# Modulated transformer layers with spatial gating, squared MLPs and stick-breaking attention

A Trainium2 kernel in raw Bass, and a series of changes to it. Each change is traced through the code, then its result is given.

Each engine runs its own instruction stream, with static loops and a few `Fori` loops, and named semaphores order every exchange between engines. SP loads weight tiles and spills tensors to DRAM; ACT cuts high parts and applies table functions, DVE cuts low parts and evacuates PSUM, Pool forms products and masks, and PE multiplies the split operands in three matmuls. SBUF is laid out by hand, so many tensors share bytes at different phases and a semaphore count must separate their uses. Sixteen modulation columns and the first normalisation come first, then the spatial-gating block, the first MLP and the key, query and value projections, then a head loop that overlaps the scores of one head with the weighting of the previous one.

## The inputs

The reference program's inputs, by name, type and shape:

~~~text
x: float32 [1, 1024, 1024]
c: float32 [1, 1024]
mod_w: float32 [2, 1024, 6144]
mod_b: float32 [2, 6144]
norm_g: float32 [2, 2, 1024]
mlp_w_up: float32 [2, 1024, 4096]
mlp_w_down: float32 [2, 4096, 1024]
a_w_in: float32 [1, 1024, 4096]
a_v_norm_g: float32 [1, 2048]
a_w_spatial: float32 [1, 8, 128, 128]
a_b_spatial: float32 [1, 8, 128]
a_w_out: float32 [1, 2048, 1024]
kv_mod_w: float32 [1024, 2048]
kv_mod_b: float32 [2048]
kv_norm_g: float32 [1024]
kv_w: float32 [1024, 2048]
k_norm_g: float32 [64]
b_w_q: float32 [1, 1024, 1024]
q_norm_g: float32 [1, 64]
b_w_out: float32 [1, 1024, 1024]
~~~

## The kernel

This version passes the check below. Parts that the changes do not touch are left out, as marked.

~~~python
import numpy as np
from contextlib import ExitStack
import concourse.bass as bass
from concourse import mybir
F32 = mybir.dt.float32
F32R = mybir.dt.float32r
ACT = mybir.ActivationFunctionType
ALU = mybir.AluOpType
AX = mybir.AxisListType
P = 128
D = 1024
S = 1024
KT = D // P
HALF = S // 2
W = 2 * D
GROUPS = 8
CHUNK = 128
NCHUNK = S // CHUNK
CT = W // P
FF = 4 * D
HEADS = 16
HD = D // HEADS
EPS = 1e-6
RING = 4
AHEAD = 3
T_V = 0
T_U = T_V + W // P
T_G = T_U + W // P
T_M0 = T_G + W // P
T_KV_V = T_M0 + 2 * (FF // P)
T_K = T_KV_V + D // P
T_Q = T_K + D // P
T_O = T_Q + D // P
T_M1 = T_O + D // P
TILES = T_M1 + 2 * (FF // P)
(SH1A, SC1A, G1A, SH2A, SC2A, G2A, SHKV, SCKV, SH1B, SC1B, G1B, SH2B, SC2B, G2B) = range(0, 14 * KT, KT)
MODS = 14 * KT
MOD_FIRST = 2 * KT
NORMS = ((SH1A, SC1A), (SH2A, SC2A), (SHKV, SCKV), (SH1B, SC1B), (SH2B, SC2B))
U_V = 0
U_SP = U_V + W // P // 2 * NCHUNK
U_U = U_SP + 2 * NCHUNK
U_G = U_U + W // P // 2 * NCHUNK
U_M0 = U_G + 4 + 3 * 12 + 8
U_KV_V = U_M0 + 8 * 12
U_K = U_KV_V + 4 * NCHUNK
U_Q = U_K + KT
U_O = U_Q + KT
U_M1 = U_O + KT
def gate_unit(q, j):
    return U_G + 4 + 12 * q + (3 if q < 3 else 2) * j
def turn_unit(q, j):
    return U_G + j if q == 0 else gate_unit(q - 1, j) + 2
# ... lines 54 to 71 left out
def freed(u):
    return u - (U_U - 3)
STRIP = [sum((KT - j) * P for j in range(b)) for b in range(KT + 1)]
STRIPS = [7, 6, 5, 4, 0, 1, 2, 3]
PIECES = [(k, part, min((KT - b) * P - part * HALF, HALF)) for k, b in enumerate(STRIPS)
          for part in range(1 if b >= 4 else 2)]
GROUP = [(g, j) for g in (1, 0) for j in range(KT - 1, 4 * g - 1, -1)]
STEPS = len(GROUP)
POOL_SHARES, DVE_SHARES = [0, 1, 2, 3, 4, 6], [5, 7]
assert len(PIECES) == STEPS
def shared(h, k):
    if k in POOL_SHARES:
        return "a_ok_pool", h * len(POOL_SHARES) + POOL_SHARES.index(k) + 1
    return "a_ok_dve", h * len(DVE_SHARES) + DVE_SHARES.index(k) + 1
class Count:
    def __init__(self, c, s=0, i=None):
        self.c, self.s, self.i = c, (s if i is not None else 0), i
    def __add__(self, n):
        return Count(self.c + n, self.s, self.i)
    def __sub__(self, n):
        return self + (-n)
    def __mul__(self, n):
        return Count(self.c * n, self.s * n, self.i)
    def __floordiv__(self, n):
        assert self.s % n == 0
        return Count(self.c // n, self.s // n, self.i)
    def __mod__(self, n):
        assert self.s % n == 0
        return self.c % n
    @property
    def v(self):
        if self.i is None or self.s == 0:
            return self.c
        return self.i * self.s + self.c
def build(nc, xT, cT, wt, modw, modb, ng, vg, qkg, spw, spb, out):
    with ExitStack() as ctx:
# ... lines 108 to 116 left out
        sem = {n: ctx.enter_context(nc.semaphore(n)) for n in sem_names}
        base = -(-nc.sbuf_base // 32) * 32
        def at(name, shape, dt, off):
            return nc.alloc_sbuf_tensor_at(name, shape, dt, offset=base + off)
        KB = 1024
        RX, RB, RH, RR, RW, RC = 0, 32 * KB, 96 * KB, 160 * KB, 192 * KB, 200 * KB
        X = at("X", [P, KT, S], F32, RX)
        H_HI = at("H_HI", [P, KT, S], F32R, RH)
        H_LO = at("H_LO", [P, KT, S], F32R, RH + 32 * KB)
        W_HI = at("W_HI", [P, 8, RING * P], F32R, RR)
        W_LO = at("W_LO", [P, 8, RING * P], F32R, RR + 16 * KB)
        RAW = at("RAW", [P, 2, 1024], F32, RW)
        MODRAW = at("MODRAW", [P, 8, P], F32, RC)
        co = [RC + 4 * KB]
        def small(name, cols):
            t = at(name, [P, cols], F32, co[0])
            co[0] += -(-cols * 4 // 32) * 32
            return t
        MODACC = small("MODACC", 2 * P)
        ONES = small("ONES", P)
        MODV = small("MODV", MODS)
        MODB = small("MODB", MODS)
        NG = small("NG", 5 * KT)
        GS = small("GS", 5 * KT)
        QKG = small("QKG", 2)
        CC = small("CC", KT)
        BS = small("BS", GROUPS)
        IDENT = small("IDENT", P)
        EPSC = small("EPSC", 1)
        ROOT = small("ROOT", 3)
        SS = small("SS", KT)
        RSTDV = small("RSTDV", KT)
        assert co[0] <= 212800, co[0]
        RS = at("RS", [P, S], F32, RB + 12 * KB)
        TT = at("TT", [P, 4, HALF], F32, RB + 4 * KB)
        HF = at("HF", [P, 4, HALF], F32, RB + 16 * KB)
        SUMSQ = at("SUMSQ", [P, S], F32, RB)
        SQ = at("SQ", [P, 2, S], F32, RB + 24 * KB)
        V = at("V", [P, NCHUNK, W], F32, RB)
        UZ_HI = [at(f"UZ_HI{e}", [P, 4, S], F32R, RH + 32 * KB * e) for e in range(2)]
        UZ_LO = [at(f"UZ_LO{e}", [P, 4, S], F32R, RH + 32 * KB * e + 16 * KB) for e in range(2)]
        HID_HI = [at(f"HID_HI{e}", [P, 4, S], F32R, RB + 32 * KB * e) for e in range(2)]
        HID_LO = [at(f"HID_LO{e}", [P, 4, S], F32R, RB + 32 * KB * e + 16 * KB) for e in range(2)]
        MOD0 = at("MOD0", [P, MOD_FIRST, 8, P], F32, RH)
        WS_HI = at("WS_HI", [P, GROUPS, CHUNK], F32R, RX)
        WS_LO = at("WS_LO", [P, GROUPS, CHUNK], F32R, RX + 4 * KB)
        VC_HI = at("VC_HI", [P, 3, W // 2], F32R, RX + 8 * KB)
        VC_LO = at("VC_LO", [P, 3, W // 2], F32R, RX + 20 * KB)
        GBC = at("GBC", [P, W], F32, RX + 24 * KB)
        VSQ = at("VSQ", [P, 2, 2 * P], F32, RX + 8 * KB)
        VSS = at("VSS", [P, NCHUNK, W // P // 2], F32, RX + 10 * KB)
        WS_RAW = at("WS_RAW", [P, GROUPS, CHUNK], F32, RX + 16 * KB)
        KSQ = at("KSQ", [P, S], F32, RB + 32 * KB)
        KRAW = at("KRAW", [P, 2, S], F32, RB + 36 * KB)
        KN = at("KN", [P, S], F32, RB + 44 * KB)
        KOUT = at("KOUT", [P, 2, S], F32R, RB + 48 * KB)
        VST = at("VST", [P, 2, 4, 2 * HD], F32R, RB + 56 * KB)
        BLK = at("BLK", [P, P], F32, RB + 60 * KB)
        QK = at("QK", [P, 4, S], F32R, RX)
        A = at("A", [P, 2, STRIP[KT]], F32, RH)
        KEEP = at("KEEP", [P, 4, S + 8], F32, RH + 36 * KB)
        VH = at("VH", [P, 2, NCHUNK, 2 * HD], F32R, RH + 36 * KB + 4 * (S + 8) * 4)
        AT_HI = at("AT_HI", [P, 3, HALF], F32R, RX + 16 * KB)
        AT_LO = at("AT_LO", [P, 3, HALF], F32R, RX + 22 * KB)
        OSUM = at("OSUM", [P, HALF], F32, RX + 28 * KB)
        SUMSQ3 = at("SUMSQ3", [P, S], F32, RH)
        SQ3 = at("SQ3", [P, 2, S], F32, RH + 4 * KB)
        OT_HI = at("OT_HI", [P, KT, S], F32R, RB)
        OT_LO = at("OT_LO", [P, KT, S], F32R, RB + 32 * KB)
        PS = ctx.enter_context(nc.psum_tensor("PS", [P, 8, HALF], F32))
        STAT = PS[:, 4:6, :]
        MODPS = PS[:, 6, 0:MODS]
        def acc(slot):
            return PS[:, 2 * slot:2 * slot + 2, :]
        def flat(ap):
            return ap.rearrange("p a b -> p (a b)")
        XD = nc.dram_tensor("x_scratch", [P, KT, S], F32).ap()
        VD = nc.dram_tensor("v_scratch", [HEADS, NCHUNK, P, 2 * HD], F32).ap()
        QKD = nc.dram_tensor("qk_scratch", [KT, P, 4, S], F32).ap()
        def raw_view(n):
            return RAW[:, n % 2, :].rearrange("p (k c) -> p k c", k=8)
        def ring_view(t, n):
            s = n % RING
            return t[:, :, s * P:(s + 1) * P]
        def read_before(n):
            a = unit_at(n.c - RING + 1)
            return Count(a, unit_at(n.c + n.s - RING + 1) - a, n.i) if n.i is not None else Count(a)
        def load_raw(sp, n):
            if n.i is not None or n.c >= 2:
                sp.wait_ge(sem["w_lo"], (n - 1).v)
            sp.dma_start(RAW[:, n % 2, :], wt[n.v]).then_inc(sem[f"raw_in{n % 2}"], 16)
        def load_mod(sp, j):
            if j.i is not None or j.c >= 1:
                sp.wait_ge(sem["mod_red"], (j + MOD_FIRST).v)
            sp.dma_start(MODRAW[:], modw[(j + MOD_FIRST).v]).then_inc(sem["mod_in"], 16)
        def cut_hi(act, n):
            act.wait_ge(sem[f"raw_in{n % 2}"], ((n // 2) * 16 + 16).v)
            if n.i is not None or n.c >= RING:
                act.wait_ge(sem["acc_full"], read_before(n).v)
            act.activation(ring_view(W_HI, n), raw_view(n), ACT.Copy).then_inc(sem["w_hi"], 1)
        def cut_lo(dve, n):
            dve.wait_ge(sem["w_hi"], (n + 1).v)
            dve.tensor_tensor(ring_view(W_LO, n), raw_view(n), ring_view(W_HI, n).bitcast(F32),
                              ALU.subtract).then_inc(sem["w_lo"], 1)
        def mod_reduce(dve, j):
            dve.wait_ge(sem["mod_mul"], (j + 1).v)
            dve.wait_ge(sem["mod_mm"], (j + MOD_FIRST - 1).v)
            dve.tensor_reduce(MODACC[:, (j % 2) * P:(j % 2 + 1) * P], MODRAW[:].rearrange("p k c -> p c k"),
                              AX.X, ALU.add).then_inc(sem["mod_red"], 1)
        def mod_mm(pe, j):
            m = j + MOD_FIRST
            pe.wait_ge(sem["mod_red"], (m + 1).v)
            pe.matmul(PS[:, 6, bass.ds(m.v, 1)], MODACC[:, (j % 2) * P:(j % 2 + 1) * P], ONES[:, 0:1],
                      start=True, stop=True).then_inc(sem["mod_mm"], 1)
        block = ctx.enter_context(nc.Block())
        @block.sync
        def _(sp):
            for dst, src in ((CC, cT), (MODB, modb), (NG, ng), (BS, spb), (QKG, qkg)):
                sp.dma_start(dst[:], src).then_inc(sem["small_in"], 16)
            def load_m0(a):
                sp.dma_start(MOD0[:, 2 * a:2 * a + 2, :, :],
                             modw[2 * a:2 * a + 2].rearrange("m p k c -> p m k c")).then_inc(sem[f"m0_in{a}"], 16)
# ... lines 239 to 254 left out
            def v_tiles(i, js):
                for j in js:
                    n = Count(T_V + j, 4, i)
                    load_raw(sp, n + 5)
                    load_mod(sp, n - T_V + 1)
# ... lines 260 to 282 left out
            for u in range(4 * NCHUNK):
                pair, chunk = divmod(u, NCHUNK)
                if chunk in (1, 7):
                    load_raw(sp, Count(T_KV_V + 2 * pair + (chunk == 7) + 5))
                sp.wait_ge(sem["acc_free"], freed(U_KV_V + u))
                sp.dma_start(VD[4 * pair:4 * pair + 4, chunk].rearrange("h p d -> p h d"),
                             VST[:, chunk % 2, :, :].bitcast(F32)).then_inc(sem[f"vs_out{chunk % 2}"], 16)
            def load_v(h, par):
                sp.dma_start(VH[:, par, :, :].bitcast(F32), VD[h.v].rearrange("c p d -> p c d")
                             ).then_inc(sem[f"v_in{par}"], 16)
            for kind, t0, c0 in ((1, T_K, 0), (0, T_Q, KT)):
                for j in range(KT):
                    load_raw(sp, Count(t0 + j + 5))
                    if c0 + j == 2 * KT - 1:
                        for b in range(2):
                            sp.wait_ge(sem[f"vs_out{b}"], 16 * 2 * NCHUNK)
                        sp.wait_ge(sem["acc_full"], U_O)
                        for par in range(2):
                            load_v(Count(par), par)
                    sp.wait_ge(sem["kq_lo"], c0 + j + 1)
                    sp.dma_start(QKD[j, :, 2 * kind:2 * kind + 2, :], KOUT[:].bitcast(F32)).then_inc(sem["kq_out"], 16)
                    if kind == 0 and j == 1:
                        sp.wait_ge(sem["kq_out"], 16 * (KT + 1))
                        sp.wait_ge(sem["x_spilled"], 16)
                        sp.wait_ge(sem["t_mul"], 16 * 4)
                        for par in range(2):
                            sp.dma_start(QK[64 * par:64 * par + 64, :, :].bitcast(F32),
                                         QKD[0, 64 * par:64 * par + 64]).then_inc(sem[f"qk_in{par}"], 16)
            sp.wait_ge(sem["kq_out"], 16 * 2 * KT)
            with sp.Fori(0, 7) as i:
                for par in range(2):
                    h = Count(par, 2, i)
                    sp.wait_ge(sem["z_full"], ((h + 1) * STEPS).v)
                    sp.dma_start(QK[64 * par:64 * par + 64, :, :].bitcast(F32), QKD[Count(1, 1, i).v, 64 * par:64 * par + 64]
                                 ).then_inc(sem[f"qk_in{par}"], 16)
                    sp.wait_ge(sem["av_done"], ((h + 1) * STEPS).v)
# ... lines 319 to 335 left out
        def _(pool):
            pool.memset(ONES[:], 1.0).then_inc(sem["consts"], 1)
            pool.memset(EPSC[:], EPS).then_inc(sem["consts"], 1)
            pool.memset(IDENT[:], 0.0).then_inc(sem["ident_ok"], 1)
            pool.wait_ge(sem["ident_ok"], 1)
            pool.affine_select(out=IDENT[:], in_=IDENT[:], compare_op=ALU.not_equal, fill=1.0, base=0,
                               pattern=[[-1, P]], channel_multiplier=1).then_inc(sem["ident_ok"], 1)
            cb = CC[:].unsqueeze(2).to_broadcast([P, 8, P])
            pool.wait_ge(sem["small_in"], 80)
            for m in range(MOD_FIRST):
                if m not in (0, MOD_FIRST - 1):
                    pool.wait_ge(sem[f"m0_in{m // 2}"], 16)
                    pool.tensor_tensor(MOD0[:, m], MOD0[:, m], cb, ALU.mult).then_inc(sem["m0_mul_pool"], 1)
            def mod_products(first, stop):
                with pool.Fori(first, stop) as i:
                    j = Count(0, 1, i)
                    pool.wait_ge(sem["mod_in"], ((j + 1) * 16).v)
                    pool.tensor_tensor(MODRAW[:], MODRAW[:], cb, ALU.mult).then_inc(sem["mod_mul"], 1)
            def scale_x(r, s):
                for i in range(16):
# ... lines 356 to 361 left out
                    sl = slice(n * HALF, (n + 1) * HALF)
                    pool.tensor_tensor(TT[:, i % 4, :], X[:, k, sl], RS[:, sl], ALU.mult).then_inc(sem["t_mul"], 1)
            scale_x(0, 0)
            pool.wait_ge(sem["spw_in"], 16)
# ... lines 366 to 377 left out
            scale_x(3, 2)
            pool.wait_ge(sem["acc_full"], U_O)
            pool.memset(KEEP[:, :, 0:1], 1.0).then_inc(sem["ident_ok"], 1)
            def mask(h, par, k):
# ... lines 382 to 398 left out
            def head(h, par):
                for k in range(KT):
                    mask(h, par, k)
                    if k - 1 in POOL_SHARES:
                        share(h, par, k - 1)
# ... lines 404 to 410 left out
        def _(act):
# ... lines 412 to 418 left out
            def load_root(i):
                act.activation(ROOT[:, i:i + 1], EPSC[:, 0:1], ACT.Sqrt)
# ... lines 421 to 425 left out
            def modulate(r):
                sh, _ = NORMS[r]
                for i in range(16):
                    n, k, b = i // 8, i % 8, 16 * r + i
                    g, s0 = GS[:, KT * r + k:KT * r + k + 1], MODV[:, sh + k:sh + k + 1]
                    act.wait_ge(sem["t_mul"], b + 1)
                    act.activation(H_HI[:, k, n * HALF:(n + 1) * HALF], TT[:, i % 4, :], ACT.Identity,
                                   bias=s0, scale=g).then_inc(sem["h_hi"], 1)
# ... lines 434 to 495 left out
            def uz_cut(q, j):
                u = turn_unit(q, j)
                act.wait_ge(sem["acc_full"], u + 1)
                act.activation(UZ_HI[q % 2][:, j, :], flat(acc(u % 2)), ACT.Copy).then_inc(sem["uz_hi"], 1)
# ... lines 500 to 515 left out
            def up(n, hx, u, e, cut):
                for j in range(4):
# ... lines 518 to 520 left out
                    p = acc((u + j) % 2)
                    act.activation(HID_HI[e][:, j, :], flat(p), ACT.Square).then_inc(sem["hid_hi"], 1)
                    act.activation(p, p, ACT.Square).then_inc(sem["hid_hi"], 1)
            def down(n, stat=None, u=0):
# ... lines 525 to 547 left out
            for u in range(4 * NCHUNK):
                pair, chunk = divmod(u, NCHUNK)
                if chunk == 0:
                    cut_hi(act, Count(T_KV_V + 2 * pair + AHEAD))
                act.wait_ge(sem["acc_full"], U_KV_V + u + 1)
                if u >= 2:
                    act.wait_ge(sem[f"vs_out{u % 2}"], 16 * (u // 2))
                src = acc(u % 2)[:, 0, 0:2 * P].rearrange("p (h d) -> p h d", h=4)
                act.activation(VST[:, u % 2, :, 0:HD], src, ACT.Copy).then_inc(sem["vs_hi"], 1)
                if chunk == NCHUNK - 1:
                    cut_hi(act, Count(T_KV_V + 2 * pair + AHEAD + 1))
            def kq_square(c, u):
                act.wait_ge(sem["acc_full"], u + 1)
                if c:
                    act.wait_ge(sem["kq_full"], 2 * c)
                act.activation(KSQ[:], flat(acc(u % 2)), ACT.Square).then_inc(sem["kq_sq"], 1)
            def kq_root(c):
                act.wait_ge(sem["kq_full"], 2 * c + 2)
                act.activation(STAT, STAT, ACT.Sqrt, bias=EPSC[:, 0:1], scale=1.0 / HD).then_inc(sem["kq_sqrt"], 1)
            def kq_hi(c):
                act.wait_ge(sem["kq_norm"], c + 1)
                if c:
                    act.wait_ge(sem["kq_out"], 16 * c)
                act.activation(KOUT[:, 0, :], KN[:], ACT.Copy).then_inc(sem["kq_hi"], 1)
            def kq(c0, t0, u0):
                for j in range(KT):
                    if j:
                        kq_square(c0 + j - 1, u0 + j - 1)
                    cut_hi(act, Count(t0 + j + AHEAD))
                    if c0 + j:
                        kq_root(c0 + j - 1)
                        kq_hi(c0 + j - 1)
                kq_square(c0 + KT - 1, u0 + KT - 1)
            kq(0, T_K, U_K)
            act.wait_ge(sem["mod_vec"], 9)
            act.wait_ge(sem["acc_full"], U_K + KT)
            modulate(3)
            kq(KT, T_Q, U_Q)
            kq_root(2 * KT - 1)
            def sig(h, par, s, first):
                k, part, w = PIECES[s]
                n, b = h * STEPS + s, STRIPS[k]
                z = PS[:, s % 3, 0:w]
                act.wait_ge(sem["z_full"], (n + 1).v)
                if not first:
                    act.wait_ge(sem["at_full"], ((h - 1) * STEPS).v)
                c = STRIP[b] + part * HALF
                act.activation(A[:, par, c:c + w], z, ACT.Sigmoid, scale=HD ** -0.5).then_inc(sem["beta_ok"], 1)
                if not (first and par == 0 and k < 4):
                    made, n = shared(h, k - 4) if k >= 4 else shared(h - 1, k + 4)
                    act.wait_ge(sem[made], n.v)
                c = 1 + part * HALF
                act.activation(KEEP[:, k % 4, c:c + w], z, ACT.Sigmoid, scale=-HD ** -0.5
                               ).then_inc(sem["keep_ok"], 1)
            def at_cut(h, s, first):
# ... lines 603 to 606 left out
                if not (first and s < 3):
                    act.wait_ge(sem["av_done"], (n - 2).v)
                act.activation(AT_HI[:, s % 3, 0:w], PS[:, 3 + s % 3, 0:w], ACT.Copy).then_inc(sem["at_hi"], 1)
            def o_copy(h, par, g, first):
                n = h * 2 + (1 - g)
                act.wait_ge(sem["av_done"], (h * STEPS + (STEPS, 4)[g]).v)
                if not (first and g == 1):
                    act.wait_ge(sem["o_lo"], n.v)
                act.activation(OSUM[0:HD, :], PS[HD:P, 6 + g, :], ACT.Copy).then_inc(sem["o_bot"], 1)
            def o_cut(h, par, g, pair):
                n = h * 2 + (1 - g)
                r = slice(HD * par, HD * par + HD)
                act.wait_ge(sem["o_sum"], (n + 1).v)
                act.activation(OT_HI[r, bass.ds(pair.v, 1), g * HALF:(g + 1) * HALF],
                               OSUM[r, :].unsqueeze(1), ACT.Copy).then_inc(sem["o_hi"], 1)
            def both(h1, p1, h2, p2, pair2, pair0, first1, first2):
                for s in range(STEPS):
                    if s < STEPS - 2 and h2 is not None:
                        at_cut(h2, s + 2, first2)
                    elif s >= STEPS - 2 and h1 is not None:
                        at_cut(h1, s + 2 - STEPS, h2 is None)
                    if pair0 is not None and s == 1:
                        o_copy(h2 - 1, 1 - p2, 0, False)
                    if pair0 is not None and s == 2:
                        o_cut(h2 - 1, 1 - p2, 0, pair0)
                    if h2 is not None and s == 5:
                        o_copy(h2, p2, 1, first2)
                    if h2 is not None and s == 6:
                        o_cut(h2, p2, 1, pair2)
                    if h1 is not None:
                        sig(h1, p1, s, first1)
                    if h2 is None and s == 9:
                        kq_hi(2 * KT - 1)
            act.wait_ge(sem["acc_full"], U_O)
            both(Count(0), 0, None, 0, None, None, True, False)
            both(Count(1), 1, Count(0), 0, Count(0), None, True, True)
            with act.Fori(0, 7) as i:
                both(Count(2, 2, i), 0, Count(1, 2, i), 1, Count(0, 1, i), Count(0, 1, i), False, False)
                both(Count(3, 2, i), 1, Count(2, 2, i), 0, Count(1, 1, i), Count(0, 1, i), False, False)
# ... lines 646 to 658 left out
        def _(dve):
            cb = CC[:].unsqueeze(2).to_broadcast([P, 8, P])
            dve.sem_inc(sem["acc_free"], 2)
            def reciprocal(s, q):
                dve.wait_ge(sem["rs_sqrt"], 2 * s + q // 2 + 1)
                c = (q % 2) * (HALF // 2)
                dve.reciprocal(RS[:, q * (HALF // 2):(q + 1) * (HALF // 2)], STAT[:, q // 2, c:c + HALF // 2]
                               ).then_inc(sem["rs_done"], 1)
            dve.wait_ge(sem["small_in"], 80)
            for m in range(MOD_FIRST):
                if m in (9, 10):
                    reciprocal(0, m - 9)
                if m in (11, 12):
                    cut_lo(dve, Count(m - 11))
                if m in (0, MOD_FIRST - 1):
                    dve.wait_ge(sem[f"m0_in{m // 2}"], 16)
                    dve.tensor_tensor(MOD0[:, m], MOD0[:, m], cb, ALU.mult).then_inc(sem["m0_mul_dve"], 1)
                    dve.wait_ge(sem["m0_mul_dve"], 1 if m == 0 else 2)
                else:
                    dve.wait_ge(sem["m0_mul_pool"], m)
                if m >= 2:
                    dve.wait_ge(sem["mod_mm"], m - 1)
                dve.tensor_reduce(MODACC[:, (m % 2) * P:(m % 2 + 1) * P], MOD0[:, m].rearrange("p k c -> p c k"),
                                  AX.X, ALU.add).then_inc(sem["mod_red"], 1)
            vec = [0]
            def mod_vectors(a, b, norms, made):
                dve.wait_ge(sem["mod_mm"], made)
                dve.tensor_tensor(MODV[:, a:b], MODPS[:, a:b], MODB[:, a:b], ALU.add).then_inc(sem["mod_vec"], 1)
                vec[0] += 1
                dve.wait_ge(sem["mod_vec"], vec[0])
                for r in norms:
                    sc = NORMS[r][1]
                    dve.scalar_tensor_tensor(GS[:, KT * r:KT * r + KT], MODV[:, sc:sc + KT], 1.0,
                                             NG[:, KT * r:KT * r + KT], ALU.add, ALU.mult
                                             ).then_inc(sem["mod_vec"], 1)
                    vec[0] += 1
            def sum_squares(s, k):
# ... lines 696 to 698 left out
                    dve.tensor_copy(total[:], sq[:, 0, :]).then_inc(sem["s_added"], 1)
                else:
                    dve.wait_ge(sem["s_added"], 8 * s + k - 1)
                    dve.tensor_tensor(total[:], total[:], sq[:, k % 2, :], ALU.add).then_inc(sem["s_added"], 1)
            def normalise(r, s, quarters):
                sh, _ = NORMS[r]
                if r:
                    for q in quarters[:2]:
                        reciprocal(s, q)
                dve.wait_ge(sem["mod_vec"], vec[0])
                def full(i):
                    k, b = i % 8, 16 * r + i
                    dve.wait_ge(sem["t_mul"], b + 1)
                    if b >= 4:
                        dve.wait_ge(sem["h_lo"], b - 3)
                    dve.tensor_scalar(HF[:, i % 4, :], TT[:, i % 4, :], GS[:, KT * r + k:KT * r + k + 1],
                                      MODV[:, sh + k:sh + k + 1], ALU.mult, ALU.add).then_inc(sem["hf_done"], 1)
                full(0)
                for i in range(16):
                    n, k, b = i // 8, i % 8, 16 * r + i
                    if i in (2, 4) and quarters:
                        reciprocal(s, quarters[1 + i // 2])
                    if i + 1 < 16:
                        full(i + 1)
                    dve.wait_ge(sem["h_hi"], b + 1)
                    dve.wait_ge(sem["hf_done"], b + 1)
                    sl = slice(n * HALF, (n + 1) * HALF)
                    dve.tensor_tensor(H_LO[:, k, sl], HF[:, i % 4, :], H_HI[:, k, sl].bitcast(F32),
                                      ALU.subtract).then_inc(sem["h_lo"], 1)
            mod_vectors(0, MOD_FIRST, (0,), MOD_FIRST)
            cut_lo(dve, Count(2))
            normalise(0, 0, range(4))
            dve.wait_ge(sem["vg_in"], 16)
            with dve.Fori(0, 4) as i:
                for j in range(2):
                    n = Count(T_V + 2 * j, 4, i)
                    cut_lo(dve, n + AHEAD)
                    for chunk in range(NCHUNK):
# ... lines 737 to 739 left out
                        dve.wait_ge(sem["v_gelu"], (u + 3).v)
                        dve.tensor_tensor(sq, v, v, ALU.mult).then_inc(sem["v_sq"], 1)
                        dve.wait_ge(sem["v_sq"], (u + 1).v)
                        dve.tensor_tensor(v, v, GBC[:, cols], ALU.mult).then_inc(sem["v_gain"], 1)
                        dve.tensor_reduce(VSS[:, chunk, bass.ds(Count(j, 2, i).v, 1)], sq, AX.X, ALU.add
                                          ).then_inc(sem["v_ss"], 1)
                        if chunk in (2, 5):
                            mod_reduce(dve, n - T_V + (chunk == 5))
                    cut_lo(dve, n + AHEAD + 1)
            dve.wait_ge(sem["v_gain"], 8 * NCHUNK)
            dve.wait_ge(sem["v_ss"], 8 * NCHUNK)
            dve.tensor_reduce(SS[:], VSS[:], AX.X, ALU.add).then_inc(sem["v_ss"], 1)
            dve.wait_ge(sem["ws_hi"], 1)
            dve.tensor_tensor(WS_LO[:], WS_RAW[:], WS_HI[:].bitcast(F32), ALU.subtract).then_inc(sem["ws_lo"], 1)
            mod_vectors(MOD_FIRST, MOD_FIRST + 8, (), MOD_FIRST + T_U)
            dve.wait_ge(sem["v_rms"], 1)
            dve.reciprocal(RSTDV[:], RSTDV[:]).then_inc(sem["v_rstd"], 1)
            dve.wait_ge(sem["v_rstd"], 1)
            def sp_cut(u):
# ... lines 759 to 761 left out
                dve.scalar_tensor_tensor(VC_LO[:, u % 3, :], v, RSTDV[:, r:r + 1], VC_HI[:, u % 3, :].bitcast(F32),
                                         ALU.mult, ALU.subtract).then_inc(sem["sp_lo"], 1)
            sp_cut(0)
            sp_cut(1)
            for u in range(2 * NCHUNK):
                if u + 2 < 2 * NCHUNK:
                    sp_cut(u + 2)
                dve.wait_ge(sem["acc_full"], U_SP + u + 1)
                dve.wait_ge(sem["sp_lo"], u + 1)
                for g in range(2, 4):
# ... lines 772 to 778 left out
            with dve.Fori(0, 4) as i:
                for j in range(2):
                    n = Count(T_U + 2 * j, 4, i)
                    cut_lo(dve, n + AHEAD)
                    for chunk in range(NCHUNK):
                        u = Count(8 * j + chunk, 16, i)
                        z = V[:, (chunk + 4) % 8, bass.ds(((n - T_U) * P).v, 2 * P)]
                        dve.wait_ge(sem["u_gelu"], (u + 1).v)
                        dve.tensor_tensor(z, acc(u % 2)[:, 0, 0:2 * P], z, ALU.mult).then_inc(sem["acc_free"], 1)
                        if chunk in (2, 5):
                            mod_reduce(dve, n - T_V + (chunk == 5))
                    cut_lo(dve, n + AHEAD + 1)
            def add_x(u, k, gate):
                dve.wait_ge(sem["acc_full"], (u + 1).v)
                dve.wait_ge(sem["acc_free"], freed(u - 1).v)
                dve.scalar_tensor_tensor(X[:, k, :], flat(acc(u % 2)), MODV[:, gate + k:gate + k + 1], X[:, k, :],
                                         ALU.mult, ALU.add).then_inc(sem["acc_free"], 1)
            pending = []
            def sum_squares_late(s, k):
                pending.append((s, k))
                if len(pending) > 1:
                    sum_squares(*pending.pop(0))
# ... lines 801 to 869 left out
                if chunk == NCHUNK - 1:
                    cut_lo(dve, Count(T_KV_V + 2 * pair + AHEAD + 1))
            def kq_copy(c, u):
                dve.wait_ge(sem["acc_full"], u + 1)
                dve.wait_ge(sem["kq_sq"], c + 1)
                dve.tensor_copy(KRAW[:, c % 2, :], flat(acc(u % 2))).then_inc(sem["acc_free"], 1)
            def kq_rest(c, u):
                dve.wait_ge(sem["kq_sqrt"], c + 1)
                if c:
                    dve.wait_ge(sem["kq_lo"], c)
                dve.reciprocal(KN[:], flat(STAT)).then_inc(sem["kq_rec"], 1)
                dve.wait_ge(sem["kq_rec"], c + 1)
                dve.wait_ge(sem["acc_free"], freed(u))
                g = QKG[:, 0:1] if c < KT else QKG[:, 1:2]
                dve.scalar_tensor_tensor(KN[:], KRAW[:, c % 2, :], g, KN[:], ALU.mult, ALU.mult
                                         ).then_inc(sem["kq_norm"], 1)
                dve.wait_ge(sem["kq_hi"], c + 1)
                dve.tensor_tensor(KOUT[:, 1, :], KN[:], KOUT[:, 0, :].bitcast(F32), ALU.subtract
                                  ).then_inc(sem["kq_lo"], 1)
            def kq(c0, t0, u0):
                for j in range(KT):
                    if j:
                        kq_copy(c0 + j - 1, u0 + j - 1)
                    cut_lo(dve, Count(t0 + j + AHEAD))
                    if c0 + j:
                        kq_rest(c0 + j - 1, u0 + j - 1)
                kq_copy(c0 + KT - 1, u0 + KT - 1)
            kq(0, T_K, U_K)
            normalise(3, 2, ())
            kq(KT, T_Q, U_Q)
            def stick(h, par, k):
                n, b = h * KT + k, STRIPS[k]
                w = (KT - b) * P
                last = max(i for i, piece in enumerate(PIECES) if piece[0] == k)
                dve.wait_ge(sem["masked"], (n + 1).v)
                if b < 4:
                    dve.wait_ge(sem["keep_ok"], (h * STEPS + last + 1).v)
                keep = KEEP[:, k % 4, 1:1 + w]
                dve.tensor_tensor_scan(keep, keep, keep, 1.0, ALU.mult, ALU.min).then_inc(sem["scanned"], 1)
                if k in DVE_SHARES:
                    dve.wait_ge(sem["scanned"], (n + 1).v)
                    dve.wait_ge(sem["masked_a"], (n + 1).v)
                    a = A[:, par, STRIP[b]:STRIP[b] + w]
                    dve.tensor_tensor(a, a, KEEP[:, k % 4, 0:w], ALU.mult).then_inc(sem["a_ok_dve"], 1)
            def at_cut(h, s):
                g, j = GROUP[s]
# ... lines 916 to 920 left out
            def o_add(h, par, g):
                n = h * 2 + (1 - g)
                r = slice(HD * par, HD * par + HD)
                dve.wait_ge(sem["o_bot"], (n + 1).v)
                dve.tensor_tensor(OSUM[r, :], PS[0:HD, 6 + g, :], OSUM[0:HD, :], ALU.add).then_inc(sem["o_sum"], 1)
            def o_cut(h, par, g, pair):
                n = h * 2 + (1 - g)
                r = slice(HD * par, HD * par + HD)
                dve.wait_ge(sem["o_hi"], (n + 1).v)
                o = (r, bass.ds(pair.v, 1), slice(g * HALF, (g + 1) * HALF))
                dve.tensor_tensor(OT_LO[o], OSUM[r, :].unsqueeze(1), OT_HI[o].bitcast(F32), ALU.subtract
                                  ).then_inc(sem["o_lo"], 1)
            def both(h1, p1, h2, p2, pair2, pair0):
                for s in range(STEPS):
                    if s < STEPS - 2 and h2 is not None:
                        at_cut(h2, s + 2)
                    elif s >= STEPS - 2 and h1 is not None:
                        at_cut(h1, s + 2 - STEPS)
                    if pair0 is not None and s == 1:
                        o_add(h2 - 1, 1 - p2, 0)
                    if pair0 is not None and s == 2:
                        o_cut(h2 - 1, 1 - p2, 0, pair0)
                    if h2 is not None and s == 5:
                        o_add(h2, p2, 1)
                    if h2 is not None and s == 6:
                        o_cut(h2, p2, 1, pair2)
                    if s == 0 and h2 is not None:
                        stick(h2, p2, KT - 1)
                    if s and h1 is not None and PIECES[s][1] == 0:
                        stick(h1, p1, PIECES[s][0] - 1)
                    if h2 is None and s == 9:
                        kq_rest(2 * KT - 1, U_Q + KT - 1)
            both(Count(0), 0, None, 0, None, None)
            both(Count(1), 1, Count(0), 0, Count(0), None)
            with dve.Fori(0, 7) as i:
                both(Count(2, 2, i), 0, Count(1, 2, i), 1, Count(0, 1, i), Count(0, 1, i))
                both(Count(3, 2, i), 1, Count(2, 2, i), 0, Count(1, 1, i), Count(0, 1, i))
            both(None, 0, Count(HEADS - 1), 1, Count(KT - 1), Count(KT - 1))
# ... lines 959 to 971 left out
        def _(pe):
            def three(dst, w_hi, w_lo, m_hi, m_lo, first, last):
                pe.matmul(dst, w_hi, m_hi, start=first, stop=False)
                pe.matmul(dst, w_hi, m_lo, start=False, stop=False)
                return pe.matmul(dst, w_lo, m_hi, start=False, stop=last)
# ... lines 977 to 982 left out
            def wide_unit(n, u, m_hi, m_lo, piece=None, between=None):
# ... lines 984 to 986 left out
                for half in range(2):
# ... lines 988 to 993 left out
                    if half == 0 and between is not None:
                        between()
                mm.then_inc(sem["acc_full"], 1)
            def first_units(n, u, piece):
                for half in range(2):
                    sl = slice(half * HALF, (half + 1) * HALF)
                    for t in range(2):
# ... lines 1001 to 1009 left out
                        if half == 1:
                            mm.then_inc(sem["acc_full"], 1)
            def narrow_units(n, u, m_hi, m_lo, ready=None):
                s = n % RING
                pe.wait_ge(sem["w_lo"], (n + 1).v)
                for m in range(2):
                    slot = (u + m) % 2
                    pe.wait_ge(sem["acc_free"], freed(u + m - 2).v)
                    for half in range(2):
                        sl = slice(half * HALF, (half + 1) * HALF)
                        for k in range(4):
                            if ready is not None and m == 0 and half == 0:
                                ready(k)
                            mm = three(PS[:, 2 * slot + half, :], W_HI[:, 2 * k + m, s * P:(s + 1) * P],
                                       W_LO[:, 2 * k + m, s * P:(s + 1) * P], m_hi[:, k, sl], m_lo[:, k, sl],
                                       k == 0, k == 3)
                    mm.then_inc(sem["acc_full"], 1)
            def token_unit(n, chunk, slot, piece=None):
                s, sl, dst = n % RING, slice(chunk * CHUNK, (chunk + 1) * CHUNK), PS[:, 2 * slot, 0:2 * P]
                for k in range(8):
# ... lines 1030 to 1034 left out
                    mm = pe.matmul(dst, H_HI[:, k, sl], lo, start=False, stop=(k == 7))
                mm.then_inc(sem["acc_full"], 1)
            pe.wait_ge(sem["consts"], 1)
            def sum_tile(k):
                pe.wait_ge(sem["sq_done"], k + 1)
                for n in range(2):
                    mm = pe.matmul(STAT[:, n, :], ONES[:], SQ[:, k % 2, n * HALF:(n + 1) * HALF],
                                   start=(k == 0), stop=(k == KT - 1))
                    if k == KT - 1:
                        mm.then_inc(sem["stat_full"], 1)
                if k < KT - 1:
                    mm.then_inc(sem["s_added"], 1)
            for m in range(MOD_FIRST):
                mod_mm(pe, Count(m - MOD_FIRST))
                for k in {1: (0, 1), 2: (2,), 3: (3, 4, 5), 4: (6,), 5: (7,)}.get(m, ()):
                    sum_tile(k)
            with pe.Fori(0, 4) as i:
                for j in range(2):
                    n = Count(T_V + 2 * j, 4, i)
                    pe.wait_ge(sem["w_lo"], (n + 2).v)
                    for chunk in range(NCHUNK):
                        u = Count(8 * j + chunk, 16, i)
# ... lines 1057 to 1060 left out
            for u in range(2 * NCHUNK):
# ... lines 1062 to 1069 left out
                for g in range(4):
                    sl = slice(g * 2 * P, (g + 1) * 2 * P)
                    dst = PS[:, 2 * (u % 2) + g // 2, (g % 2) * 2 * P:(g % 2 + 1) * 2 * P]
                    mm = three(dst, WS_HI[:, 4 * half + g, :], WS_LO[:, 4 * half + g, :], VC_HI[:, u % 3, sl],
                               VC_LO[:, u % 3, sl], True, True)
                mm.then_inc(sem["acc_full"], 1)
            pe.wait_ge(sem["sp_z"], 2 * NCHUNK)
            pe.wait_ge(sem["sp_zd"], 2 * NCHUNK)
# ... lines 1078 to 1144 left out
            def head_sums(c):
                pe.wait_ge(sem["kq_sq"], c + 1)
                pe.wait_ge(sem["consts"], 5)
                if c:
                    pe.wait_ge(sem["kq_rec"], c)
                for n in range(2):
                    pe.matmul(STAT[:, n, :], BLK[:], KSQ[:, n * HALF:(n + 1) * HALF], start=True, stop=True
                              ).then_inc(sem["kq_full"], 1)
            def kq(c0, t0, u0, piece):
                for j in range(KT):
                    wide_unit(Count(t0 + j), Count(u0 + j), H_HI, H_LO, piece if j == 0 else None,
                              (lambda: head_sums(c0 + j - 1)) if j else None)
                head_sums(c0 + KT - 1)
# ... lines 1158 to 1172 left out
            def turn(h, par, s, first):
                g, j = GROUP[s]
                n = h * STEPS + s
                if j == KT - 1:
                    made = [shared(h, 3)] if g else [shared(h, 6), shared(h, 7)]
                    for name, count in made:
                        pe.wait_ge(sem[name], count.v)
                if not (first and s < 3):
                    pe.wait_ge(sem["at_lo"], (n - 2).v)
                elif s == 1:
                    pe.wait_ge(sem["kq_rec"], 2 * KT)
                for b in range(min(j - 4 * g + 1, 4)):
                    t = 4 * g + b
                    c = STRIP[t] + (j - t) * P
                    mm = pe.transpose(PS[:, 3 + s % 3, b * P:(b + 1) * P], A[:, par, c:c + P], IDENT[:])
                mm.then_inc(sem["at_full"], 1)
            def weigh(h, par, s, first):
                g, j = GROUP[s]
                n = h * STEPS + s
                w = min(j - 4 * g + 1, 4) * P
                if s == 0:
                    pe.wait_ge(sem[f"v_in{par}"], ((h // 2) * 16 + 16).v)
                if j == KT - 1 and not first:
                    pe.wait_ge(sem["o_sum"], (h * 2 - g).v)
# ... lines 1197 to 1199 left out
                pe.matmul(dst, VH[:, par, j, :], AT_LO[:, s % 3, 0:w], start=False, stop=(j == 4 * g)
                          ).then_inc(sem["av_done"], 1)
            def both(h1, p1, h2, p2, first1, first2):
                for s in range(STEPS):
                    if s < STEPS - 2 and h2 is not None:
                        turn(h2, p2, s + 2, first2)
                    elif s >= STEPS - 2 and h1 is not None:
                        turn(h1, p1, s + 2 - STEPS, h2 is None)
                    if h1 is not None:
                        scores(h1, p1, s, first1)
                    if h2 is not None:
                        weigh(h2, p2, s, first2)
            pe.wait_ge(sem["acc_free"], freed(U_O - 1))
            pe.wait_ge(sem["ident_ok"], 3)
            both(Count(0), 0, None, 0, True, False)
# ... lines 1215 to 1224 left out
def tiles_of(w, rows):
    cols = 1024 // rows
    k, n = w.shape
    a = w.reshape(k // (rows * P), rows, P, n // cols, cols)
    return a.transpose(0, 3, 2, 1, 4).reshape(-1, P, 1024)
def column(v):
    return np.ascontiguousarray(v.reshape(-1, P).T)
# ... lines 1232 to 1238 left out
def kernel(x, c, mod_w, mod_b, norm_g, mlp_w_up, mlp_w_down, a_w_in, a_v_norm_g, a_w_spatial, a_b_spatial,
# ... lines 1240 to 1265 left out
    aps = [nc.dram_tensor(f"in_{n}", a.shape, mybir.dt.from_np(a.dtype), kind="ExternalInput").ap()
           for n, a in arrays.items()]
    out = nc.dram_tensor("out_x", (P, KT, S), F32, kind="ExternalOutput").ap()
# ... lines 1269 to 1273 left out
~~~

## The check

Each version is built for the chip and then run in the instruction-level simulator with its race detector on. The run must end, and the outputs must be finite and agree with the reference within bounds. A version can fail by a data race (a PSUM bank conflict among them), a semaphore race, a deadlock, NaN or inf, wrong values, a read of memory that it has not written, or a refusal by the build. The simulator fills memory that was never written with NaN and refuses most reads of bytes that still belong to an earlier tile.

## Change 1, to the kernel above

~~~diff
--- before.py
+++ after.py
@@ -293,12 +293,6 @@
             for kind, t0, c0 in ((1, T_K, 0), (0, T_Q, KT)):
                 for j in range(KT):
                     load_raw(sp, Count(t0 + j + 5))
-                    if c0 + j == 2 * KT - 1:
-                        for b in range(2):
-                            sp.wait_ge(sem[f"vs_out{b}"], 16 * 2 * NCHUNK)
-                        sp.wait_ge(sem["acc_full"], U_O)
-                        for par in range(2):
-                            load_v(Count(par), par)
                     sp.wait_ge(sem["kq_lo"], c0 + j + 1)
                     sp.dma_start(QKD[j, :, 2 * kind:2 * kind + 2, :], KOUT[:].bitcast(F32)).then_inc(sem["kq_out"], 16)
                     if kind == 0 and j == 1:
@@ -309,6 +303,13 @@
                             sp.dma_start(QK[64 * par:64 * par + 64, :, :].bitcast(F32),
                                          QKD[0, 64 * par:64 * par + 64]).then_inc(sem[f"qk_in{par}"], 16)
             sp.wait_ge(sem["kq_out"], 16 * 2 * KT)
+            for b in range(2):
+                sp.wait_ge(sem[f"vs_out{b}"], 16 * 2 * NCHUNK)
+            def load_v(h, par):
+                sp.dma_start(VH[:, par, :, :].bitcast(F32), VD[h.v].rearrange("c p d -> p c d")).then_inc(sem[f"v_in{par}"], 16)
+            sp.wait_ge(sem["acc_full"], U_O)
+            for par in range(2):
+                load_v(Count(par), par)
             with sp.Fori(0, 7) as i:
                 for par in range(2):
                     h = Count(par, 2, i)
~~~

The change moves the first two `load_v` calls, with their `vs_out` and `acc_full` waits, from the last query tile to after SP's final `kq_out` wait. Two things are to be checked: whether `VH` is still written only after the last reads of `H_HI` and `H_LO`, and whether SP's wait on `kq_out` depends on nothing that itself needs `v_in`.

`VH` starts at `RH + 36 * KB + 4 * (S + 8) * 4`, byte 53376 of that region, and its 8192 bytes end at 61568. `H_HI` fills bytes 0 to 32767 and `H_LO` 32768 to 65535, so `VH` lies inside `H_LO`. The last matmul of query unit `U_Q + KT - 1` raises `acc_full` to `U_O`, and the Trainium skill's TensorE page says matmuls complete in program order. The moved loads still follow `sp.wait_ge(sem["acc_full"], U_O)`, so all those reads are over. Each `vs_out` semaphore counts 16 stores, 256, which equals `16 * 2 * NCHUNK`.

SP's wait for 256 on `kq_out` needs the store behind `kq_lo` 16. DVE raises that in `kq_rest` at `s == 9` of `both(Count(0), 0, None, 0, None, None)`, and ACT answers with `kq_hi` at the same step, needing `kq_norm` 16 and `kq_out` 240 from fifteen stores already issued. DVE's earlier `stick` calls concern head 0 only. The `v_in` wait stands in `weigh`, which PE's first `both` never calls because `h2` is `None`. PE issues all head 0 scores before that wait, so no circle exists.

Verdict: it passes the check.

Result: the version passed the check.

## Change 2, on top of change 1

~~~diff
--- before.py
+++ after.py
@@ -287,9 +287,6 @@
                 sp.wait_ge(sem["acc_free"], freed(U_KV_V + u))
                 sp.dma_start(VD[4 * pair:4 * pair + 4, chunk].rearrange("h p d -> p h d"),
                              VST[:, chunk % 2, :, :].bitcast(F32)).then_inc(sem[f"vs_out{chunk % 2}"], 16)
-            def load_v(h, par):
-                sp.dma_start(VH[:, par, :, :].bitcast(F32), VD[h.v].rearrange("c p d -> p c d")
-                             ).then_inc(sem[f"v_in{par}"], 16)
             for kind, t0, c0 in ((1, T_K, 0), (0, T_Q, KT)):
                 for j in range(KT):
                     load_raw(sp, Count(t0 + j + 5))
@@ -344,7 +341,7 @@
             cb = CC[:].unsqueeze(2).to_broadcast([P, 8, P])
             pool.wait_ge(sem["small_in"], 80)
             for m in range(MOD_FIRST):
-                if m not in (0, MOD_FIRST - 1):
+                if m % 5:
                     pool.wait_ge(sem[f"m0_in{m // 2}"], 16)
                     pool.tensor_tensor(MOD0[:, m], MOD0[:, m], cb, ALU.mult).then_inc(sem["m0_mul_pool"], 1)
             def mod_products(first, stop):
@@ -562,10 +559,9 @@
                 if c:
                     act.wait_ge(sem["kq_full"], 2 * c)
                 act.activation(KSQ[:], flat(acc(u % 2)), ACT.Square).then_inc(sem["kq_sq"], 1)
-            def kq_root(c):
+            def kq_rest(c):
                 act.wait_ge(sem["kq_full"], 2 * c + 2)
                 act.activation(STAT, STAT, ACT.Sqrt, bias=EPSC[:, 0:1], scale=1.0 / HD).then_inc(sem["kq_sqrt"], 1)
-            def kq_hi(c):
                 act.wait_ge(sem["kq_norm"], c + 1)
                 if c:
                     act.wait_ge(sem["kq_out"], 16 * c)
@@ -576,15 +572,14 @@
                         kq_square(c0 + j - 1, u0 + j - 1)
                     cut_hi(act, Count(t0 + j + AHEAD))
                     if c0 + j:
-                        kq_root(c0 + j - 1)
-                        kq_hi(c0 + j - 1)
+                        kq_rest(c0 + j - 1)
                 kq_square(c0 + KT - 1, u0 + KT - 1)
             kq(0, T_K, U_K)
             act.wait_ge(sem["mod_vec"], 9)
             act.wait_ge(sem["acc_full"], U_K + KT)
             modulate(3)
             kq(KT, T_Q, U_Q)
-            kq_root(2 * KT - 1)
+            kq_rest(2 * KT - 1)
             def sig(h, par, s, first):
                 k, part, w = PIECES[s]
                 n, b = h * STEPS + s, STRIPS[k]
@@ -636,8 +631,6 @@
                         o_cut(h2, p2, 1, pair2)
                     if h1 is not None:
                         sig(h1, p1, s, first1)
-                    if h2 is None and s == 9:
-                        kq_hi(2 * KT - 1)
             act.wait_ge(sem["acc_full"], U_O)
             both(Count(0), 0, None, 0, None, None, True, False)
             both(Count(1), 1, Count(0), 0, Count(0), None, True, True)
@@ -667,16 +660,17 @@
                                ).then_inc(sem["rs_done"], 1)
             dve.wait_ge(sem["small_in"], 80)
             for m in range(MOD_FIRST):
-                if m in (9, 10):
-                    reciprocal(0, m - 9)
-                if m in (11, 12):
-                    cut_lo(dve, Count(m - 11))
-                if m in (0, MOD_FIRST - 1):
+                if m == 9:
+                    for q in range(4):
+                        reciprocal(0, q)
+                    cut_lo(dve, Count(0))
+                    cut_lo(dve, Count(1))
+                if m % 5 == 0:
                     dve.wait_ge(sem[f"m0_in{m // 2}"], 16)
                     dve.tensor_tensor(MOD0[:, m], MOD0[:, m], cb, ALU.mult).then_inc(sem["m0_mul_dve"], 1)
-                    dve.wait_ge(sem["m0_mul_dve"], 1 if m == 0 else 2)
+                    dve.wait_ge(sem["m0_mul_dve"], m // 5 + 1)
                 else:
-                    dve.wait_ge(sem["m0_mul_pool"], m)
+                    dve.wait_ge(sem["m0_mul_pool"], m - m // 5)
                 if m >= 2:
                     dve.wait_ge(sem["mod_mm"], m - 1)
                 dve.tensor_reduce(MODACC[:, (m % 2) * P:(m % 2 + 1) * P], MOD0[:, m].rearrange("p k c -> p c k"),
@@ -703,9 +697,8 @@
                     dve.tensor_tensor(total[:], total[:], sq[:, k % 2, :], ALU.add).then_inc(sem["s_added"], 1)
             def normalise(r, s, quarters):
                 sh, _ = NORMS[r]
-                if r:
-                    for q in quarters[:2]:
-                        reciprocal(s, q)
+                for q in quarters[:2]:
+                    reciprocal(s, q)
                 dve.wait_ge(sem["mod_vec"], vec[0])
                 def full(i):
                     k, b = i % 8, 16 * r + i
@@ -728,7 +721,7 @@
                                       ALU.subtract).then_inc(sem["h_lo"], 1)
             mod_vectors(0, MOD_FIRST, (0,), MOD_FIRST)
             cut_lo(dve, Count(2))
-            normalise(0, 0, range(4))
+            normalise(0, 0, ())
             dve.wait_ge(sem["vg_in"], 16)
             with dve.Fori(0, 4) as i:
                 for j in range(2):
@@ -898,6 +891,7 @@
             kq(0, T_K, U_K)
             normalise(3, 2, ())
             kq(KT, T_Q, U_Q)
+            kq_rest(2 * KT - 1, U_Q + KT - 1)
             def stick(h, par, k):
                 n, b = h * KT + k, STRIPS[k]
                 w = (KT - b) * P
@@ -949,8 +943,6 @@
                         stick(h2, p2, KT - 1)
                     if s and h1 is not None and PIECES[s][1] == 0:
                         stick(h1, p1, PIECES[s][0] - 1)
-                    if h2 is None and s == 9:
-                        kq_rest(2 * KT - 1, U_Q + KT - 1)
             both(Count(0), 0, None, 0, None, None)
             both(Count(1), 1, Count(0), 0, Count(0), None)
             with dve.Fori(0, 7) as i:
~~~

The change finishes the last query tile through `kq_rest` before the head loop, redivides the `MOD0` products by `m % 5`, and gathers the first four reciprocals at `m == 9`. Two things are to be checked: whether the `m0_mul_pool` and `m0_mul_dve` thresholds match the products issued, and whether the engines' waits around the early `kq_rest` calls form no cycle.

Pool multiplies `MOD0[:, m]` where `m % 5` is nonzero: 1 to 4, 6 to 9 and 11 to 14, twelve products. Through column m it has issued `m - m // 5` of them, the exact threshold: 4 at m = 4, 5 at m = 6, 9 at m = 11, 12 at m = 14. DVE multiplies columns 0, 5, 10 and 15 and waits for `m // 5 + 1`, that is 1, 2, 3 and 4. Each reduction therefore follows its own product. The four quarters of `RS` are taken once, since `normalise(0, 0, ())` adds none. PE runs `sum_tile(7)` after the `mod_mm` of column 5, which needs `mod_red` 6, and DVE has issued nine reductions before `m == 9`, so PE's part of `STAT` needs no reduction that DVE has yet to issue.

For tile 15, ACT's `kq_square` gives `kq_sq` 16, PE's `head_sums` gives `kq_full` 32, and ACT's root gives `kq_sqrt` 16. DVE then raises `kq_rec` and `kq_norm` to 16, ACT `kq_hi`, and DVE `kq_lo`. ACT also needs `kq_out` 240, the fifteen stores that SP issues before it waits for `kq_lo` 16. DVE's `freed(u)` wait is met by its own earlier `kq_copy`. PE queues `head_sums` ahead of its first `both`, so no link needs a head score and the chain closes on nothing.

Verdict: it passes the check.

Result: the version passed the check.

## Change 3, to the kernel above

~~~diff
--- before.py
+++ after.py
@@ -36,6 +36,9 @@
 (SH1A, SC1A, G1A, SH2A, SC2A, G2A, SHKV, SCKV, SH1B, SC1B, G1B, SH2B, SC2B, G2B) = range(0, 14 * KT, KT)
 MODS = 14 * KT
 MOD_FIRST = 2 * KT
+MOD_PE = [m for m in range(MOD_FIRST) if m % 3 == 2]
+MOD_DVE = [0, MOD_FIRST - 1]
+MOD_POOL = [m for m in range(MOD_FIRST) if m not in MOD_PE + MOD_DVE]
 NORMS = ((SH1A, SC1A), (SH2A, SC2A), (SHKV, SCKV), (SH1B, SC1B), (SH2B, SC2B))
 U_V = 0
 U_SP = U_V + W // P // 2 * NCHUNK
@@ -342,10 +345,9 @@
                                pattern=[[-1, P]], channel_multiplier=1).then_inc(sem["ident_ok"], 1)
             cb = CC[:].unsqueeze(2).to_broadcast([P, 8, P])
             pool.wait_ge(sem["small_in"], 80)
-            for m in range(MOD_FIRST):
-                if m not in (0, MOD_FIRST - 1):
-                    pool.wait_ge(sem[f"m0_in{m // 2}"], 16)
-                    pool.tensor_tensor(MOD0[:, m], MOD0[:, m], cb, ALU.mult).then_inc(sem["m0_mul_pool"], 1)
+            for m in MOD_POOL:
+                pool.wait_ge(sem[f"m0_in{m // 2}"], 16)
+                pool.tensor_tensor(MOD0[:, m], MOD0[:, m], cb, ALU.mult).then_inc(sem["m0_mul_pool"], 1)
             def mod_products(first, stop):
                 with pool.Fori(first, stop) as i:
                     j = Count(0, 1, i)
@@ -666,16 +668,19 @@
                                ).then_inc(sem["rs_done"], 1)
             dve.wait_ge(sem["small_in"], 80)
             for m in range(MOD_FIRST):
-                if m in (9, 10):
-                    reciprocal(0, m - 9)
-                if m in (11, 12):
-                    cut_lo(dve, Count(m - 11))
-                if m in (0, MOD_FIRST - 1):
+                if m in (8, 9, 10, 11):
+                    reciprocal(0, m - 8)
+                if m in (12, 13):
+                    cut_lo(dve, Count(m - 12))
+                if m in MOD_PE:
+                    dve.sem_inc(sem["mod_red"], 1)
+                    continue
+                if m in MOD_DVE:
                     dve.wait_ge(sem[f"m0_in{m // 2}"], 16)
                     dve.tensor_tensor(MOD0[:, m], MOD0[:, m], cb, ALU.mult).then_inc(sem["m0_mul_dve"], 1)
-                    dve.wait_ge(sem["m0_mul_dve"], 1 if m == 0 else 2)
+                    dve.wait_ge(sem["m0_mul_dve"], MOD_DVE.index(m) + 1)
                 else:
-                    dve.wait_ge(sem["m0_mul_pool"], m)
+                    dve.wait_ge(sem["m0_mul_pool"], MOD_POOL.index(m) + 1)
                 if m >= 2:
                     dve.wait_ge(sem["mod_mm"], m - 1)
                 dve.tensor_reduce(MODACC[:, (m % 2) * P:(m % 2 + 1) * P], MOD0[:, m].rearrange("p k c -> p c k"),
@@ -702,9 +707,8 @@
                     dve.tensor_tensor(total[:], total[:], sq[:, k % 2, :], ALU.add).then_inc(sem["s_added"], 1)
             def normalise(r, s, quarters):
                 sh, _ = NORMS[r]
-                if r:
-                    for q in quarters[:2]:
-                        reciprocal(s, q)
+                for q in quarters[:2]:
+                    reciprocal(s, q)
                 dve.wait_ge(sem["mod_vec"], vec[0])
                 def full(i):
                     k, b = i % 8, 16 * r + i
@@ -727,7 +731,7 @@
                                       ALU.subtract).then_inc(sem["h_lo"], 1)
             mod_vectors(0, MOD_FIRST, (0,), MOD_FIRST)
             cut_lo(dve, Count(2))
-            normalise(0, 0, range(4))
+            normalise(0, 0, ())
             dve.wait_ge(sem["vg_in"], 16)
             with dve.Fori(0, 4) as i:
                 for j in range(2):
@@ -873,11 +877,15 @@
                 dve.wait_ge(sem["acc_full"], u + 1)
                 dve.wait_ge(sem["kq_sq"], c + 1)
                 dve.tensor_copy(KRAW[:, c % 2, :], flat(acc(u % 2))).then_inc(sem["acc_free"], 1)
+            def kq_reciprocal(c, q, parts):
+                dve.wait_ge(sem["kq_sqrt"], c + 1)
+                if c and q == 0:
+                    dve.wait_ge(sem["kq_lo"], c)
+                sl = slice(q * S // parts, (q + 1) * S // parts)
+                r = dve.reciprocal(KN[:, sl], flat(STAT)[:, sl])
+                if q == parts - 1:
+                    r.then_inc(sem["kq_rec"], 1)
             def kq_rest(c, u):
-                dve.wait_ge(sem["kq_sqrt"], c + 1)
-                if c:
-                    dve.wait_ge(sem["kq_lo"], c)
-                dve.reciprocal(KN[:], flat(STAT)).then_inc(sem["kq_rec"], 1)
                 dve.wait_ge(sem["kq_rec"], c + 1)
                 dve.wait_ge(sem["acc_free"], freed(u))
                 g = QKG[:, 0:1] if c < KT else QKG[:, 1:2]
@@ -892,6 +900,7 @@
                         kq_copy(c0 + j - 1, u0 + j - 1)
                     cut_lo(dve, Count(t0 + j + AHEAD))
                     if c0 + j:
+                        kq_reciprocal(c0 + j - 1, 0, 1)
                         kq_rest(c0 + j - 1, u0 + j - 1)
                 kq_copy(c0 + KT - 1, u0 + KT - 1)
             kq(0, T_K, U_K)
@@ -948,6 +957,8 @@
                         stick(h2, p2, KT - 1)
                     if s and h1 is not None and PIECES[s][1] == 0:
                         stick(h1, p1, PIECES[s][0] - 1)
+                    if h2 is None and s in (2, 4, 6, 7):
+                        kq_reciprocal(2 * KT - 1, (2, 4, 6, 7).index(s), 4)
                     if h2 is None and s == 9:
                         kq_rest(2 * KT - 1, U_Q + KT - 1)
             both(Count(0), 0, None, 0, None, None)
@@ -1045,7 +1056,15 @@
                 if k < KT - 1:
                     mm.then_inc(sem["s_added"], 1)
             for m in range(MOD_FIRST):
-                mod_mm(pe, Count(m - MOD_FIRST))
+                if m in MOD_PE:
+                    pe.wait_ge(sem["small_in"], 80)
+                    pe.wait_ge(sem[f"m0_in{m // 2}"], 16)
+                    for k in range(KT):
+                        mm = pe.matmul(PS[:, 6, m:m + 1], MOD0[:, m, k, :], CC[:, k:k + 1], start=(k == 0),
+                                       stop=(k == KT - 1))
+                    mm.then_inc(sem["mod_mm"], 1)
+                else:
+                    mod_mm(pe, Count(m - MOD_FIRST))
                 for k in {1: (0, 1), 2: (2,), 3: (3, 4, 5), 4: (6,), 5: (7,)}.get(m, ()):
                     sum_tile(k)
             with pe.Fori(0, 4) as i:
~~~

The change computes five first modulation columns by accumulating matmuls on PE, takes all four first reciprocals inside the DVE loop, and splits the last `kq_reciprocal` into quarters. Two things are to be checked: whether each `mod_red` count, including those from `dve.sem_inc`, implies that the `MODACC` slot is written, and whether `kq_rec` covers all four slices of `KN`.

`MOD_PE` is columns 2, 5, 8, 11 and 14. For m = 0 and m = 1 DVE issues a `tensor_reduce` into `MODACC` slots 0 and 1, each adding 1 to `mod_red` on completion. At m = 2 it runs `dve.sem_inc(sem["mod_red"], 1)` and continues, with no wait in between. The Trainium skill's PSUM page states that a sequencer instruction waits only for earlier instructions to be dispatched, so its increment can fire while they are in flight.

`mod_mm` needs `mod_red` 1 for column 0 and 2 for column 1. With the reduction of column 1 still running, one completed reduction plus the bare increment already make 2. PE then reads slot 1 of `MODACC` before its first write; if the reduction of column 0 is also unfinished, slot 0 is exposed the same way. The count no longer proves that the slot is written.

The last reciprocal writes four slices of 256 columns at steps 2, 4, 6 and 7. Only the fourth raises `kq_rec`, to 16, and it is the last of the four on DVE's FIFO queue, so `KN` is covered. The uninitialised read of `MODACC` comes in the opening loop.

Verdict: it reads memory that it has not written, or goes out of bounds.

Result: the version read memory that it had not written, or went out of bounds.

~~~text
RuntimeError: Attempt to read data for sbuf tensor MODACC_56 (id: 13) accessed memory that's uninitialized
~~~
